# A change to a kernel

A Trainium2 kernel in raw Bass. Each change is traced through the code before it is run; then its result is given, and at the end why.

## The inputs

From the reference program:

~~~python
D_MODEL = 1024
BATCH = 1
SEQ = 256
DEPTH = 2
CHUNK = 64
HG_HEADS = 4
HG_DK = 128
HG_W = HG_HEADS * HG_DK
RET_HEADS = 4
RET_DK = 128
RET_DV = 256
RET_QK = RET_HEADS * RET_DK
RET_V = RET_HEADS * RET_DV
ML_HEADS = 4
ML_DK = 128
ML_DV = 256
ML_QK = ML_HEADS * ML_DK
ML_V = ML_HEADS * ML_DV
CONV_W = 4
D_FF = 4 * D_MODEL
EPS = 1e-6
GATE_CAP = 15.0
ROPE_BASE = 10000.0
N_EVEN = (DEPTH + 1) // 2
N_ODD = DEPTH // 2
EVEN_IN = 4 * HG_W + 2 * RET_QK + 2 * RET_V
EVEN_OUT = HG_W + RET_V
ODD_IN = 2 * ML_QK + 2 * ML_V + 2 * ML_HEADS
DEPTH_2 = 1
N_HEADS_ATTN = 8
HEAD_DIM = 64
ATTN_WIDTH = N_HEADS_ATTN * HEAD_DIM
MOBA_BLOCK = 256
MOBA_TOPK = 3
Q_CHUNK = 32
ROPE_THETA = 500000.0
ROT_DIM = HEAD_DIM // 4
CONV_WIDTH = 512
CONV_K = 3
N_BRANCH = 2
IN_COLS = 3 * ATTN_WIDTH + 3 * CONV_WIDTH + N_BRANCH * D_MODEL
N_GROUPS = 4
EXPERTS_PER_GROUP = 8
N_EXPERTS = N_GROUPS * EXPERTS_PER_GROUP
TOPK_IN_GROUP = 2
D_EXPERT = 512
MOE_BLOCK = 128
N_MOD = 6
def setup_inputs(seed=0):
    out = dict(first_inputs(seed))
    for name, value in second_inputs(seed + 1).items():
        if name != "x":
            out[name + "_2"] = value
    return out
def setup_inputs(seed=0):
    import zlib
    import numpy as np
    out = dict(_drawn_inputs(seed))
    spreads = {}
    factors = {'hg_lower_bound': 2.865,
     'od_conv_b': 6.742,
     'b_ada_2': 5.265,
     'g_norm1_2': 8.0,
     'g_norm2_2': 35.877,
     'g_q_2': 64.0,
     'g_k_2': 64.0,
     'conv_b_2': 64.0,
     'b_rg_2': 64.0,
     'b_re_2': 64.0,
     'w_pa_2': 3.709}
    for name, (base, spread) in spreads.items():
        noise = np.random.default_rng([zlib.crc32(name.encode()), seed]).standard_normal(out[name].shape)
        drawn = base * np.exp(spread * noise) if base else spread * noise
        out[name] = __import__('jax').numpy.asarray(drawn.astype(out[name].dtype))
    for name, factor in factors.items():
        out[name] = (out[name] * factor).astype(out[name].dtype)
    return out
~~~

## The kernel

This version passes the check below. Parts that the changes do not touch are left out, as marked.

~~~python
from contextlib import ExitStack
import numpy as np
import concourse.bass as bass
from concourse import mybir
F32 = mybir.dt.float32
ALU = mybir.AluOpType
ACT = mybir.ActivationFunctionType
AX = mybir.AxisListType
P = 128
T = 256
TT = T // P
D = 1024
KT = D // P
# ... lines 14 to 20 left out
AH, AD = 8, 64
NE, NG, EG, DE = 32, 4, 8, 512
# ... lines 23 to 44 left out
ADA = 6
C_ID = 0
C_TRI = C_ID + P
C_CAU = C_TRI + P
# ... lines 49 to 52 left out
C_ONE = C_FIRST + 8
C_PLACE = C_ONE + P
C_STEP = C_PLACE + 64
C_AHEAD = C_STEP + 8
C_KEEP = C_AHEAD + 64
# ... lines 58 to 81 left out
ADA_PARTS = 2
AR_END = 14592
CAP = 32
# ... lines 85 to 121 left out
    for tt in range(TT):
# ... lines 123 to 138 left out
        at = M_DEC + h * 3 * P
# ... lines 140 to 145 left out
    for tt in range(TT):
# ... lines 147 to 149 left out
def block_program(nc, A, out):
    ctx = ExitStack()
    with ctx:
        sems = {}
        def sem(name):
            if name not in sems:
                sems[name] = ctx.enter_context(nc.semaphore(name))
            return sems[name]
# ... lines 158 to 161 left out
        X = sb("x_rows", P, TT, D)
# ... lines 163 to 166 left out
        PR = sb("proj_rows", P, TT, 10 * NB)
# ... lines 168 to 171 left out
        CK = sb("constants", P, C_KEEP)
        GC = sb("g_cols", P, R_END)
        BC = sb("b_ada_cols", P, 48)
        MC = sb("mod_cols", P, 4, KT)
        GM = sb("gain_cols", P, 2, KT)
        ST = sb("stats", P, 256)
        HN = sb("head_gains", P, 128 + 256 + 256 + 128)
# ... lines 179 to 182 left out
        PS = ctx.enter_context(nc.psum_tensor("PS", [P, 8, NB], F32))
# ... lines 184 to 235 left out
        PRF = PR[:, :, :].rearrange("p a b -> p (a b)")
        AC = PRF[:, 2 * K1:5 * K1].rearrange("p (a b) -> p a b", a=ADA)
        AWH = [v.rearrange("p (k n) -> p k n", k=KT // ADA_PARTS)
# ... lines 239 to 241 left out
        def product_sums(b):
            m = SEVEN.index(b)
            home = PRF[:, 6 * K1:10 * K1] if layer_phase(b) in (1, 3) else W[:, SLOTS, :]
            t3, t2, t4 = [home[:, i * K1:(i + 1) * K1].rearrange("p (k n) -> p k n", k=4)
# ... lines 246 to 271 left out
        CWC, SEL, RK = [HN[:, i * TT * NE:(i + 1) * TT * NE].rearrange("p (t e) -> p t e", t=TT) for i in range(3)]
        XG = X[:, 0, :].rearrange("p (k t) -> p k t", k=KT)
# ... lines 274 to 279 left out
        RNDS = sb_i("rounds", P, 1)
        CS = ST[:, 104:112]
        IDN = CK[:, C_ID:C_ID + P]
        ONE = CK[:, C_ONE:C_ONE + P]
# ... lines 284 to 301 left out
        def rounds(eng):
            eng.wait_ge(sem("rounds"), 1)
# ... lines 304 to 349 left out
        def _(sp):
# ... lines 351 to 357 left out
            sp.dma_start(IDN, A["keep"][:, 0:P]).then_inc(sem("const_in"), 16)
            for tt in range(TT):
                sp.dma_start(X[:, tt, :], xv[:, tt, :]).then_inc(sem(f"x{tt}_in"), 16)
# ... lines 361 to 383 left out
            def ada_load(l, i):
                n = ADA * ADA_PARTS * l + i
                if i >= len(AWH):
                    sp.wait_ge(sem("ada_free"), n - len(AWH) + 1)
                k = slice(i % ADA_PARTS * (KT // ADA_PARTS), (i % ADA_PARTS + 1) * (KT // ADA_PARTS))
                src = n_type(A["w_ada_2"][0], n // ADA_PARTS * NB)[:, k, :]
                sp.dma_start(AWH[i % len(AWH)], src).then_inc(sem(f"ada{i % len(AWH)}_full"), 16)
# ... lines 391 to 466 left out
            for half in range(2):
                at = slice(half * NB, (half + 1) * NB)
                for tt in range(TT):
                    sp.wait_ge(sem(f"x_final{tt}"), half + 1)
                    sp.dma_start(out_v[:, tt, at], X[:, tt, at]).then_inc(sem("out_stored"), 16)
            sp.wait_ge(sem("out_stored"), 64)
        @block.gpsimd
        def _(pool):
# ... lines 475 to 513 left out
            t2 = PR[:, 1, 512:1024].rearrange("p (h d) -> p h d", h=8)
# ... lines 515 to 529 left out
            pool.sem_inc(sem("rope_done"), 1)
# ... lines 531 to 546 left out
        def _(pe):
            mm = nc.tensor.matmul
            def quad(bank, srcs):
                for j, s in enumerate(srcs):
                    last = nc.tensor.transpose(PS[:, bank, j * P:(j + 1) * P], s, IDN)
# ... lines 552 to 557 left out
            def keep_warm(bank, n):
                for _ in range(n):
                    mm(PS[:, bank, :], IDN, CK[:, 0:NB], start=True, stop=True)
            def open_rows(tt, halves=(0, 1)):
                for half in halves:
                    mm(PS[:, 2 * tt + half, :], IDN, X[:, tt, half * NB:(half + 1) * NB],
# ... lines 564 to 571 left out
            def proj_block(b, norm=None):
# ... lines 573 to 576 left out
                for tt in range(TT):
                    for k in range(KT):
# ... lines 579 to 582 left out
                        last = mm(PS[:, 2 * (n % 2) + tt, :], HT[:, k, tt * P:(tt + 1) * P], wn(s)[:, k, :],
                                  start=(k == 0), stop=(k == KT - 1))
                last.then_inc(sem("block_used"), 1)
                proj_n[0] += 1
            def seven_block(b, behind_first=None, ahead_of_last=None):
                s, n, m = slot_of(b), proj_n[0], SEVEN.index(b)
                w = wn(s)
                b11, t1, b21, b22 = w[:, 0:4, 0:T], w[:, 0:4, T:NB], w[:, 4:8, 0:T], w[:, 4:8, T:NB]
                t2, t3, t4 = product_sums(b)
# ... lines 592 to 594 left out
                def product(at, lhs, rhs, first):
                    for k in range(4):
                        last = mm(at, lhs[:, k, :], rhs[:, k, :], start=(first and k == 0), stop=(k == 3),
                                  skip_group_check=not first)
# ... lines 599 to 611 stand in the diff
                pe.wait_ge(sem("part_read"), 4 * m + 3)
                product(x, s3, t3, False).then_inc(sem("proj_part"), 1)
                product(z, HT[:, 4:8, 0:P], b21, True).then_inc(sem("proj_part"), 1)
# ... lines 615 to 630 stand in the diff
                pe.wait_ge(sem("y_rows"), 3 * l + 2)
                for j in range(2):
                    last = mm(PS[:, 2 + j, :], ONE, AC[:, 4 + j, :], start=True, stop=True)
                last.then_inc(sem("mod_raw"), 1)
            def out_block(b, lhs, k0, first, last_k, bank=0, mark=True, tile1=(), between=None):
                s = slot_of(b)
                pe.wait_ge(sem(f"slot{s}_full"), fulls(b))
                def step(tt, kk, n):
                    return mm(PS[:, bank + 2 * tt + n, :], lhs[:, k0 + kk, tt * P:(tt + 1) * P],
# ... lines 640 to 660 left out
            def idle_products(n, rhs):
                for _ in range(n):
                    mm(PS[:, 3, 0:rhs.shape[1]], IDN, rhs, start=True, stop=True)
            pe.wait_ge(sem("const_in"), 16)
            idle_products(3, IDN)
            pe.wait_ge(sem("row0_in"), 16)
            nc.tensor.transpose(PS[:, 0, 0:8], ROWS[0:8, 0:P], IDN[0:8, 0:8]).then_inc(sem("cols_ready"), 1)
            pe.wait_ge(sem("x0_in"), 16)
            idle_products(1, X[:, 0, 0:NB])
            tile_transposes(0, 0)
            idle_products(1, X[:, 0, 0:NB])
# ... lines 672 to 685 left out
            nc.tensor.transpose(PS[:, 4, 0:R_END], ROWS[0:R_END, 0:P], IDN[0:R_END, 0:R_END])
            nc.tensor.transpose(PS[:, 5, 0:48], ROWS[0:48, P:2 * P], IDN[0:48, 0:48])\
# ... lines 688 to 697 left out
            def level(n):
# ... lines 699 to 707 left out
                if n == 8:
                    for h in range(4):
                        last = mm(PS[:, bank, h * P:(h + 1) * P], k[:, h, 0:P], q[:, h, P:T],
                                  start=True, stop=True)
                else:
                    for tt in range(TT):
                        for h in range(4):
                            last = mm(PS[:, bank + tt, h * P:(h + 1) * P], k[:, h, tt * P:(tt + 1) * P],
# ... lines 716 to 728 left out
            for tt in range(TT):
                for h in range(4):
                    o = PS[:, 6 + tt, h * P:(h + 1) * P]
                    last = mm(o, SC[:, 4 * tt + h, :], PR[:, tt, 2 * NB + h * P:2 * NB + (h + 1) * P],
                              start=True, stop=(tt == 0))
                    if tt:
                        last = mm(o, S01[:, h, :], PR[:, 0, 2 * NB + h * P:2 * NB + (h + 1) * P],
# ... lines 736 to 752 left out
            def scores(lhs, waits):
                for h in range(4):
                    pe.wait_ge(sem(waits[h][0]), waits[h][1])
                    mm(PS[:, 4 + h, 0:T], lhs[:, 4 + h, 0:P], lhs[:, h, 0:T], start=True, stop=True)
# ... lines 757 to 765 stand in the diff
                        for i, (left, st) in enumerate(parts):
                            last = mm(o, left, PR[:, st, v], start=(i == 0), stop=(i == len(parts) - 1))
                        if dens is not None:
                            for i, (left, st) in enumerate(parts):
                                last = mm(dens[:, tt, h:h + 1], left, ONE[:, 0:1],
# ... lines 771 to 782 left out
            def seven_up(l, g):
# ... lines 784 to 786 left out
                b11, t1, b21, b22 = w[:, 0:4, 0:T], w[:, 0:4, T:NB], w[:, 4:8, 0:T], w[:, 4:8, T:NB]
                t2, t3, t4 = product_sums(b)
# ... lines 789 to 791 left out
                def product(at, cols, rows, first):
                    for j in range(2):
                        for k in range(4):
                            last = mm(at[:, j * P:(j + 1) * P], cols[:, k, j * P:(j + 1) * P], rows[:, k, :],
                                      start=(first and j == 0 and k == 0), stop=(k == 3), skip_group_check=True)
                    return last
                pe.wait_ge(sem(f"slot{s}_full"), fulls(b))
                if g >= 2:
# ... lines 800 to 808 stand in the diff
                pe.wait_ge(sem("part_read"), 4 * m + 3)
# ... lines 810 to 816 stand in the diff
                s = slot_of(base)
                pe.wait_ge(sem(f"slot{s}_full"), fulls(base))
                for tt in range(TT):
                    for j in range(4):
                        if tt == 0 and j == 3:
                            tile_transposes(norm, 1)
                        for k in range(KT):
# ... lines 824 to 826 left out
                            last = mm(PS[:, 4 + j // 2, at:at + P], wn(s)[:, k, j * P:(j + 1) * P],
                                      HT[:, k, tt * P:(tt + 1) * P], start=(tt == 0 and j % 2 == 0 and k == 0),
                                      stop=(k == KT - 1), skip_group_check=True)
# ... lines 830 to 834 left out
                def product(bank, g, lhs, k0, rows, rhs):
                    for i in range(2):
                        last = mm(PS[:, bank, :], lhs[:, k0 + i, rows], rhs[:, i, :],
# ... lines 838 to 865 left out
            for k in range(KT):
                for g in range(2):
                    last = mm(PS[32 * g:32 * g + 4, 7, g * T:(g + 1) * T], WG[:, k, 4 * g:4 * g + 4], HT[:, k, :],
                              start=(k == 0), stop=(k == KT - 1), tile_position=(0, 32 * g))
# ... lines 870 to 924 left out
            pe.wait_ge(sem("at_exp"), 2 * AH)
# ... lines 926 to 932 left out
            for tt in range(TT):
                for h in range(AH):
                    o = PS[:, 6 + tt, h * AD:(h + 1) * AD]
                    v = slice(1024 + h * AD, 1024 + (h + 1) * AD)
                    for st in range(tt + 1):
                        last = mm(o, APT[:, 3 * h + tt + st, :], PR[:, st, v], start=(st == 0), stop=(st == tt))
# ... lines 939 to 968 left out
            def router(tt):
                for i, k in enumerate((0, 4, 1, 5, 2, 6, 3, 7)):
                    columns_ready(5, tt, k)
                    last = mm(PS[:, 2, tt * 64:tt * 64 + NG + NE], HT[:, k, tt * P:(tt + 1) * P], WR[:, k, :],
                              start=(i == 0), stop=(i == KT - 1), skip_group_check=True)
# ... lines 974 to 982 left out
            pe.wait_ge(sem("x_new"), 15)
            open_rows(1, (1,))
# ... lines 985 to 997 stand in the diff
                        last = mm(PS[:, 6 + dt // 4, (dt % 4) * P:(dt % 4 + 1) * P], XN[:, tt, dt * P:(dt + 1) * P],
                                  SEL1[:, tt, :, :], start=(tt == 0), stop=(tt == TT - 1))
                    if dt % 4 == 3:
                        last.then_inc(sem("ex_gather"), 1)
            def scatter(half, last_quad=False):
                for tt in range(TT):
                    last = mm(PS[:, 2 * tt + half, :], SWT[:, tt * P:(tt + 1) * P], YSB[:, half * NB:(half + 1) * NB],
# ... lines 1005 to 1007 left out
            def quad_of_experts(q, r):
# ... lines 1009 to 1016 left out
                for kind in range(2):
# ... lines 1018 to 1020 left out
                    for k in range(KT):
                        if kind == 0:
                            pe.wait_ge(sem(("ex_xg0", "ex_xg1")[k // 4]), 4 * n + k % 4 + 1)
                        for x in range(GRP):
                            w = moe_slot(q * QB + kind * GRP + x).rearrange("p (k n) -> p k n", k=KT)
                            last = mm(PS[CAP * x:CAP * (x + 1), 4 + kind, :], XG[:, k, CAP * x:CAP * (x + 1)],
                                      w[:, k, :], start=(k == 0), stop=(k == KT - 1), tile_position=(0, CAP * x))
# ... lines 1028 to 1036 left out
                for j in range(4):
                    last = nc.tensor.transpose(PS[:, 4, j * P:(j + 1) * P], HIDR[:, j * P:(j + 1) * P], IDN)
                last.then_inc(sem("ex_T"), 1)
                pe.wait_ge(sem("ex_weights"), n + 1)
                for tt in range(TT):
                    last = nc.tensor.transpose(PS[:, 5, tt * P:(tt + 1) * P],
                                               SELW[:, tt, :, :].rearrange("p e c -> p (e c)"), IDN)
# ... lines 1044 to 1050 left out
                for half in range(2):
# ... lines 1052 to 1058 left out
                    else:
                        pe.wait_ge(sem(("ex_xg0", "ex_xg1")[half]), 4 * n + 8)
# ... lines 1061 to 1082 left out
        def _(act):
            a = nc.scalar.activation
            chain = [0]
            def link(ins):
                chain[0] += 1
                ins.then_inc(sem("act_step"), 1)
                act.wait_ge(sem("act_step"), chain[0])
# ... lines 1090 to 1101 left out
            def part(b, i):
                m, bank = SEVEN.index(b), part_bank(b)
                at = (0, 512, T, 768)[i]
                src = PS[:, bank + 1, T:NB] if i == 1 else PS[:, bank, 0:T]
                act.wait_ge(sem("proj_part"), 5 * m + i + 1)
                a(part_rows(b)[:, at:at + T], src, ACT.Copy).then_inc(sem("part_read"), 1)
# ... lines 1108 to 1124 left out
            def stream_square(n, i):
                tt, at, to = PIECES[i]
                act.wait_ge(sem("x_new"), 3 * (n - 1) + i + 1)
                a(XN[:, tt, at], X[:, tt, at], ACT.Square, scale=D ** -0.5, accum_out=ST[:, to:to + 1])\
# ... lines 1129 to 1131 left out
            a(XN[:, 0, :], X[:, 0, :], ACT.Square, scale=D ** -0.5, accum_out=ST[:, 0:1]).then_inc(sem("x_sq"), 1)
# ... lines 1133 to 1135 left out
            for half, to in ((LEFT, 1), (RIGHT, 4)):
                a(XN[:, 1, half], X[:, 1, half], ACT.Square, scale=D ** -0.5, accum_out=ST[:, to:to + 1])\
                    .then_inc(sem("x_sq"), 1)
            act.wait_ge(sem("lb_shifted"), 1)
            a(LB, LB, ACT.Exp).then_inc(sem("lb_exp"), 1)
# ... lines 1141 to 1168 left out
            def level_exp(n):
                act.wait_ge(sem("hg_diff"), n)
                a(EX[(n - 1) % 2], EX[(n - 1) % 2], ACT.Exp).then_inc(sem("hg_exp"), 1)
            for b, levels in ((4, (1, 2, 3, 4)), (5, (5, 6)), (6, (7, 8)), (7, ())):
                at = B_EV_IN + b
                if b > 4:
# ... lines 1175 to 1177 left out
                    part(at, 2)
                    for n in levels:
# ... lines 1180 to 1187 stand in the diff
                    level_exp(3)
                    part(at, 3)
# ... lines 1190 to 1209 left out
            def high_half(n, tt):
                act.wait_ge(sem("gm_ready"), n - 3)
                act.wait_ge(sem("xT_ready"), 4 * n + 2 * tt + 2)
                for k in range(4, KT):
                    a(HT[:, k, tt * P:(tt + 1) * P], PS[:, 5 + 2 * tt, (k - 4) * P:(k - 3) * P],
                      ACT.Identity, bias=MC[:, 2 * (n - 4), k:k + 1], scale=GM[:, n - 4, k:k + 1])\
# ... lines 1216 to 1295 left out
            act.sem_inc(sem("gates_taken"), 1)
            link(a(GF[:, 1, :], GF[:, 1, :], ACT.Exp, scale=-GCAP))
# ... lines 1298 to 1310 left out
            a(GR[:, 6, :], GR[:, 5, :], ACT.Exp, scale=-1.0).then_inc(sem("gates_done"), 1)
# ... lines 1312 to 1317 left out
            a(HBW, HBW, ACT.Exp, scale=-1.0).then_inc(sem("wexp"), 1)
# ... lines 1319 to 1349 left out
            for q in range(4):
                tt, half = q // 2, q % 2
                act.wait_ge(sem("qk_T_raw"), q + 1)
                a(T2[:, 4 * half:4 * half + 4, tt * P:(tt + 1) * P],
# ... lines 1354 to 1359 stand in the diff
                a(AS[:, h, P:3 * P], AS[:, h, P:3 * P], ACT.Exp, bias=ST[:, 40 + h:41 + h], scale=AD ** -0.5,
                  accum_out=ST[:, 56 + h:57 + h]).then_inc(sem("at_exp"), 1)
            part(IN[5], 0)
# ... lines 1363 to 1377 stand in the diff
                act.wait_ge(sem("at_pT_raw"), q + 1)
                a(APT[:, 4 * q:4 * q + 4, :], PS[:, 4 + q % 4, :].rearrange("p (h t) -> p h t", h=4), ACT.Copy)\
# ... lines 1380 to 1408 left out
                      PS[:, 4 + 2 * tt + half, :].rearrange("p (h t) -> p h t", h=4), ACT.Copy)\
                        .then_inc(sem("mg_T"), 1)
# ... lines 1411 to 1420 stand in the diff
                    a(XG[:, k, :], PS[:, 6, k * P:(k + 1) * P], ACT.Identity, bias=MC[:, 2, k:k + 1],
                      scale=GM[:, 1, k:k + 1]).then_inc(sem("ex_xg0"), 1)
            def quad_of_experts(n, last_quad):
                act.wait_ge(sem("block_used"), n * QB + (B_MOE + GRP))
                a(SGU, PS[:, 4, :], ACT.Silu).then_inc(sem("ex_silu"), 1)
                act.wait_ge(sem("ex_T"), n + 1)
                a(HIDT, PS[:, 4, :].rearrange("p (k t) -> p k t", k=4), ACT.Copy).then_inc(sem("ex_hT"), 1)
# ... lines 1428 to 1433 stand in the diff
            n_rounds = rounds(act)
            with act.If(n_rounds > 1):
                with act.Fori(1, n_rounds) as r:
                    take_gather(r * QUADS)
# ... lines 1438 to 1440 left out
            for half in range(2):
                act.wait_ge(sem(f"moe_half{half}"), n_rounds * TT)
                a(X[:, 0, half * NB:(half + 1) * NB], PS[:, half, :], ACT.Copy).then_inc(sem("x_final0"), 1)
        @block.vector
        def _(dve):
            v = nc.vector
            chain = [0]
            def link(ins):
                chain[0] += 1
                ins.then_inc(sem("dve_step"), 1)
                dve.wait_ge(sem("dve_step"), chain[0])
            def tell(ins, name, value):
                ins.then_inc(sem(name), 1)
                dve.wait_ge(sem(name), value)
# ... lines 1455 to 1459 left out
            def scaled_by_rows(tt):
                rstd()
                rows = X[:, tt, :].rearrange("t (p k) -> t k p", k=KT)
                for half in range(2):
                    v.tensor_scalar(XN[:, tt, half * NB:(half + 1) * NB].rearrange("t (k p) -> t k p", k=4),
                                    rows[:, 4 * half:4 * half + 4, :], ST[:, tt:tt + 1], None, ALU.mult)\
                        .then_inc(sem("xn_ready"), 1)
            def scaled_rows(tt):
                rstd()
                for at in (slice(0, NB), slice(NB, D)):
                    v.tensor_scalar(XN[:, tt, at], X[:, tt, at], ST[:, tt:tt + 1], None, ALU.mult)\
# ... lines 1471 to 1504 left out
            def added(r, tt, at, count):
                tell(v.scalar_tensor_tensor(X[:, tt, at], (GY if r % 2 else XN)[:, tt, at], ST[:, 2 + tt:3 + tt],
                                            X[:, tt, at], ALU.mult, ALU.add), "x_new", 3 * r + count)
            def second_added(r):
# ... lines 1509 to 1511 left out
                dve.sem_inc(sem("res_done"), 1)
# ... lines 1513 to 1524 left out
            def row_halves(b):
# ... lines 1526 to 1533 left out
                link(v.tensor_tensor(s2, s1, a11, ALU.subtract))
                link(v.tensor_tensor(s3, a11, a21, ALU.subtract))
                v.tensor_tensor(s4, a12, s2, ALU.subtract).then_inc(sem("row_sums"), 1)
            def col_sums(b):
                m, s = SEVEN.index(b), slot_of(b)
                w = wn(s)
                b11, b12, b22 = w[:, 0:4, 0:T], w[:, 0:4, T:NB], w[:, 4:8, T:NB]
                t2, t3, _ = product_sums(b)
                dve.wait_ge(sem(f"slot{s}_full"), fulls(b))
# ... lines 1543 to 1552 stand in the diff
                if m:
                    dve.wait_ge(sem("proj_part"), 5 * m - 1)
                v.tensor_tensor(t4, wn(slot_of(b))[:, 4:8, 0:T], t2, ALU.subtract).then_inc(sem("col_sums"), 1)
            def part_sums(b, cols):
# ... lines 1557 to 1561 left out
                tell(v.tensor_tensor(PR[:, 1, cols + T:cols + NB], c[:, NB:NB + T], c[:, NB + T:2 * NB], ALU.add),
                     "part_sum", m + 1)
            def column_modulation(l):
# ... lines 1565 to 1567 left out
                link(v.tensor_tensor(MC[:, 2 * l:2 * l + 2, :].rearrange("p a b -> p (a b)"), PS[:, 7, 0:16],
# ... lines 1569 to 1575 left out
            def head_norm(src, sq, groups, width, g, gate, tmp, name, value, gate_at=None):
                v.tensor_reduce(ST[:, 16:16 + groups], sq, AX.X, ALU.add).then_inc(sem("sums_ready"), 1)
# ... lines 1578 to 1583 left out
                for tt in range(TT):
                    tell(v.tensor_tensor(gate[tt], gate[tt], tmp[:, tt * half:(tt + 1) * half, :], ALU.mult),
                         name + "_half", 2 * (value - 1) + tt + 1)
                dve.sem_inc(sem(name), 1)
# ... lines 1588 to 1593 left out
            tell(v.tensor_tensor(LB, LB, midb(BO, 3), ALU.subtract), "lb_shifted", 1)
            transposed(1, GC[:, R_G:R_G + 8])
            row_halves(B_EV_IN)
            col_sums(B_EV_IN + 1)
# ... lines 1598 to 1604 left out
            col_sums(B_EV_IN + 2)
# ... lines 1606 to 1610 left out
            tell(v.tensor_tensor(F, F, midb(BO, 2), ALU.add), "hg_f", 1)
# ... lines 1612 to 1693 left out
            col_sums(B_EV_IN + 9)
# ... lines 1695 to 1704 left out
            for h in range(4):
                dve.wait_ge(sem("score_raw"), h + 1)
                tell(v.tensor_tensor(PT[:, h, :], PS[:, 4 + h, 0:3 * P],
                                     MX[:, M_DEC + h * 3 * P:M_DEC + (h + 1) * 3 * P], ALU.mult), "score_p", h + 1)
# ... lines 1709 to 1715 left out
            def hidden_sums(l, g):
# ... lines 1717 to 1720 left out
                link(v.tensor_tensor(S3[:, at, :], a11, a21, ALU.subtract))
                link(v.tensor_tensor(a21, a21, a22, ALU.add))
                link(v.tensor_tensor(S2[:, at, :], a21, a11, ALU.subtract))
                v.tensor_tensor(S4[:, at, :], a12, S2[:, at, :], ALU.subtract).then_inc(sem("hid_sums"), 1)
            def weight_sums(l, base, g):
# ... lines 1726 to 1731 left out
                b11, b12, b21, b22 = w[:, 0:2, 0:NB], w[:, 0:2, NB:D], w[:, 2:4, 0:NB], w[:, 2:4, NB:D]
                link(v.tensor_tensor(T3W[e], b22, b12, ALU.subtract))
                link(v.tensor_tensor(b12, b12, b11, ALU.subtract))
                link(v.tensor_tensor(T2W[e], b22, b12, ALU.subtract))
                v.tensor_tensor(T4W[e], b21, T2W[e], ALU.subtract).then_inc(sem("w_sums"), 1)
            def up_sums(l, g):
# ... lines 1738 to 1743 left out
                tell(v.tensor_tensor(HID[:, 4 * g + 2:4 * g + 4, P:T], c[:, 4:6, :], c[:, 6:8, :], ALU.add),
                     "part_sum", m + 1)
# ... lines 1746 to 1758 stand in the diff
                dve.wait_ge(sem("y_p1"), l + 1)
                dve.wait_ge(sem("y_part"), p0 + 2)
# ... lines 1761 to 1766 left out
                tell(v.tensor_tensor(XN[:, 0, RIGHT], XN[:, 0, RIGHT], PS[:, 4, :], ALU.add), "y_rows", 3 * l + 1)
# ... lines 1768 to 1771 left out
                tell(v.tensor_tensor(XN[:, 1, RIGHT], YA1, PS[:, 3, :], ALU.add), "y_rows", 3 * l + 2)
# ... lines 1773 to 1775 left out
                tell(v.tensor_tensor(XN[:, 1, LEFT], YA1, PS[:, 6, :], ALU.add), "y_rows", 3 * l + 3)
# ... lines 1777 to 1782 left out
                else:
                    for i, g in enumerate((GC[:, R_G1:R_G1 + 8], BC[:, 40:48])):
                        tell(v.scalar_tensor_tensor(GM[:, i, :], MC[:, 2 * i + 1, :], 1.0, g, ALU.add, ALU.mult),
                             "gm_ready", i + 1)
                    gain, shift = GM[:, 0, :], MC[:, 0, :]
# ... lines 1788 to 1792 left out
            def mlp(l, base):
# ... lines 1794 to 1796 left out
                col_sums(base + 1)
                last_sum(base + 1)
                for g in range(1, NGRP):
                    if g < NGRP - 1:
                        col_sums(base + g + 1)
# ... lines 1802 to 1809 left out
                for g in range(2, NGRP):
                    weight_sums(l, base, g)
                    for i in range(ADA_PARTS * (g - 2) + 1, min(ADA_PARTS * (g - 1) + 1, ADA * ADA_PARTS)):
# ... lines 1813 to 1816 left out
            col_sums(B_OD_IN + 1)
# ... lines 1818 to 1846 left out
            dve.sem_inc(sem("conv_sum"), 1)
# ... lines 1848 to 1856 left out
            dve.sem_inc(sem("wexp_in"), 1)
# ... lines 1858 to 1929 left out
            dve.sem_inc(sem("qk_ready"), 1)
# ... lines 1931 to 1954 left out
            dve.wait_ge(sem("at_exp"), 2 * AH)
# ... lines 1956 to 1983 left out
            dve.sem_inc(sem("pa_taken"), 1)
# ... lines 1985 to 1988 left out
            for half in range(2):
# ... lines 1990 to 1994 left out
                tell(v.tensor_tensor(ga[half], ga[half], gb[half], ALU.add), "merged", half + 1)
            def gated_residual(i, tt, at, name, count):
# ... lines 1997 to 1999 left out
                tell(v.tensor_tensor(X[:, tt, at], X[:, tt, at], XN[:, tt, at], ALU.add), "x_new", 13 + i)
# ... lines 2001 to 2004 left out
            transposed(0, GM[:, 1, :], MC[:, 2, :])
            scaled_by_rows(1)
            transposed(1, GM[:, 1, :], MC[:, 2, :])
            dve.wait_ge(sem("router_raw"), 1)
            scratch = PRF[:, 2 * BW + D:2 * BW + 2 * D]
            L = scratch[:, 0:TT * (NG + NE)].rearrange("p (t n) -> p t n", t=TT)
            link(v.tensor_tensor(L, PS[:, 2, 0:128].rearrange("p (t n) -> p t n", t=2)[:, :, 0:NG + NE],
                                 midb(RB[:, :], TT), ALU.add))
            dve.sem_inc(sem("router_taken"), 1)
            gl = L[:, :, 0:NG]
            el = L[:, :, NG:NG + NE].rearrange("p t (g e) -> p t g e", g=NG)
# ... lines 2016 to 2021 left out
            def ranks(x, width, at):
                other = x.unsqueeze(2).to_broadcast([P, TT, width, width])
                own = x.unsqueeze(3).to_broadcast([P, TT, width, width])
                ahead = CK[:, C_AHEAD:C_AHEAD + 64].rearrange("p (a b) -> p a b", a=8)[:, 0:width, 0:width]
                by = st(at, TT, width, width)
                link(v.tensor_tensor(by, other, own, ALU.subtract))
                link(v.tensor_tensor(by, by, ahead.unsqueeze(1).to_broadcast([P, TT, width, width]), ALU.is_ge))
                rank = st(at + TT * width * width, TT, width)
                link(v.tensor_reduce(rank, by, AX.X, ALU.add))
                return rank
            hg = st(0, TT, NG)
            link(v.tensor_scalar(hg, ranks(gl, NG, 16), 0.5, None, ALU.is_lt))
            sel = st(64, TT, EG, NG)
            link(v.tensor_tensor(sel, el.rearrange("p t g e -> p t e g"),
                                 hg.unsqueeze(2).to_broadcast([P, TT, EG, NG]), ALU.mult))
            le = st(128, TT, EG)
            link(v.tensor_reduce(le, sel, AX.X, ALU.add))
            h1, h2, both = st(144, TT, EG), st(160, TT, EG), st(176, TT, EG)
            rank = ranks(le, EG, 192)
            link(v.tensor_scalar(both, rank, 1.5, None, ALU.is_lt))
            def by_expert(x):
                return x.unsqueeze(2).to_broadcast([P, TT, NG, EG])
            of_group = hg.unsqueeze(3).to_broadcast([P, TT, NG, EG])
            def table(t):
                return t.rearrange("p t (g e) -> p t g e", g=NG)
            tell(v.tensor_tensor(table(SEL), of_group, by_expert(both), ALU.mult), "chosen", 1)
            link(v.tensor_reduce(ST[:, 64:66], gl, AX.X, ALU.max))
            tell(v.tensor_tensor(ST[:, 72:80].rearrange("p (t g) -> p t g", t=TT), gl, colb(ST[:, 64:66], NG),
                                 ALU.subtract), "r_rows", 1)
            PLACE = CK[:, C_PLACE:C_PLACE + CAP].unsqueeze(1).unsqueeze(1).to_broadcast([P, TT, GRP, CAP])
            def of_quad(table, i):
                return table[:, :, bass.ds(i * GRP, GRP)].unsqueeze(3).to_broadcast([P, TT, GRP, CAP])
# ... lines 2054 to 2073 stand in the diff
            link(v.tensor_tensor(ST[:, 102:104], ST[:, 102:104], ST[:, 100:102], ALU.mult))
            link(v.reciprocal(ST[:, 102:104], ST[:, 102:104]))
            link(v.tensor_tensor(ST[:, 98:100], ST[:, 98:100], ST[:, 102:104], ALU.mult))
            link(v.tensor_tensor(h1, h1, colb(ST[:, 102:104], EG), ALU.mult))
            link(v.tensor_tensor(h2, h2, colb(ST[:, 98:100], EG), ALU.mult))
            link(v.tensor_tensor(h1, h1, h2, ALU.add))
            link(v.tensor_tensor(table(CWC), of_group, by_expert(h1), ALU.mult))
# ... lines 2081 to 2091 stand in the diff
                v.tensor_tensor(HIDR.rearrange("s (k p) -> s p k", k=4), SGU.rearrange("s (p k) -> s p k", k=4),
                                PS[:, 5, :].rearrange("s (p k) -> s p k", k=4), ALU.mult).then_inc(sem("ex_hid"), 1)
                if not last_quad:
# ... lines 2095 to 2098 left out
                if not last_quad:
                    weights(n + 1, i + 1)
                    take_gather(n + 1)
# ... lines 2102 to 2104 left out
                v.tensor_tensor(YSB[:, NB:D], PS[:, 7, :], GA[:, 1, NB:D], ALU.mult).then_inc(sem("ex_y1"), 1)
            def next_round(r):
                v.tensor_scalar(RK, RK, -float(CAP), None, ALU.add).then_inc(sem("next_places"), 1)
# ... lines 2108 to 2114 stand in the diff
            next_round(0)
            n_rounds = rounds(dve)
            with dve.If(n_rounds > 1):
                with dve.Fori(1, n_rounds) as r:
                    weights(r * QUADS, 0)
                    take_gather(r * QUADS)
# ... lines 2121 to 2124 left out
            for half in range(2):
                dve.wait_ge(sem(f"moe_half{half}"), n_rounds * TT)
                v.tensor_copy(X[:, 1, half * NB:(half + 1) * NB], PS[:, 2 + half, :]).then_inc(sem("x_final1"), 1)
# ... lines 2128 to 2146 left out
~~~

## The check

Each version is built for the chip and then run in the instruction-level simulator with its race detector on. The run must end, and the outputs must be finite and agree with the reference within bounds. A version can fail by a data race, a semaphore race, a deadlock, NaN or inf, wrong values, a read of memory that it has not written, or a refusal by the build. The simulator fills memory that was never written with NaN and refuses most reads of bytes that still belong to an earlier tile.

## Change 1, to the kernel above

~~~diff
--- before.py
+++ after.py
@@ -599,13 +599,14 @@
                     return last
                 pe.wait_ge(sem(f"slot{s}_full"), fulls(b))
                 pe.wait_ge(sem("row_sums"), 1 + layer_phase(b))
-                pe.wait_ge(sem("col_sums"), 2 * m + 1)
+                pe.wait_ge(sem("col_sums"), 3 * m + 1)
                 pe.wait_ge(sem("proj_taken"), n - 1)
                 product(x, HT[:, 0:4, 0:P], b11, True).then_inc(sem("proj_part"), 1)
                 if behind_first:
                     behind_first()
                 product(y, s1, t1, True).then_inc(sem("proj_part"), 1)
                 pe.wait_ge(sem("part_read"), 4 * m + 1)
+                pe.wait_ge(sem("col_sums"), 3 * m + 2)
                 product(x, s2, t2, False).then_inc(sem("proj_part"), 1)
                 pe.wait_ge(sem("part_read"), 4 * m + 2)
                 product(y, s4, b22, False)
@@ -615,16 +616,14 @@
                 if ahead_of_last:
                     ahead_of_last()
                 pe.wait_ge(sem("part_read"), 4 * m + 4)
-                pe.wait_ge(sem("col_sums"), 2 * m + 2)
+                pe.wait_ge(sem("col_sums"), 3 * m + 3)
                 product(x, HT[:, 4:8, P:T], t4, False).then_inc(sem("block_used"), 1)
                 proj_n[0] += 1
             def column_modulation(l):
                 pe.wait_ge(sem("ada_free"), ADA * ADA_PARTS * (l + 1))
-                for i in range(2):
-                    sums = AC[:, 2 * i:2 * i + 2, :].rearrange("q a b -> q (a b)")
-                    by_k = sums.rearrange(("q (k p) -> q k p", "q (p k) -> q k p")[l], k=KT)
-                    for k in range(KT):
-                        last = mm(PS[:, 7, 8 * i + k:8 * i + k + 1], by_k[:, k, :], ONE[:, 0:1],
+                for j in range(4):
+                    for n in range(4):
+                        last = mm(PS[:, 7, 4 * j + n:4 * j + n + 1], AC[:, j, n * P:(n + 1) * P], ONE[:, 0:1],
                                   start=True, stop=True)
                 last.then_inc(sem("mod_raw"), 1)
             def row_modulation(l):
@@ -757,9 +756,10 @@
                     mm(PS[:, 4 + h, T:T + P], lhs[:, 4 + h, P:T], lhs[:, h, P:T], start=True, stop=True)\
                         .then_inc(sem("score_raw"), 1)
             def values(col, n, dens=None, tile0=None):
-                pe.wait_ge(sem("score_p"), 4 * n)
                 for tt in range(TT):
                     for h in range(4):
+                        if tt == 0:
+                            pe.wait_ge(sem("score_p"), 4 * (n - 1) + h + 1)
                         v = slice(col + h * RV_D, col + (h + 1) * RV_D)
                         o = PS[:, 4 + 2 * tt + h // 2, (h % 2) * RV_D:(h % 2 + 1) * RV_D]
                         parts = [(PT[:, h, 0:P], 0)] if tt == 0 else [(PT[:, h, P:2 * P], 0), (PT[:, h, 2 * P:3 * P], 1)]
@@ -800,9 +800,10 @@
                     pe.wait_ge(sem("hid_relu"), relus(l, g - 2))
                 product(x, b11, HT[:, 0:4, 0:P], True).then_inc(sem("proj_part"), 1)
                 pe.wait_ge(sem("row_sums"), 1 + layer_phase(b))
-                pe.wait_ge(sem("col_sums"), 2 * m + 1)
+                pe.wait_ge(sem("col_sums"), 3 * m + 1)
                 product(y, t1, s1, True).then_inc(sem("proj_part"), 1)
                 pe.wait_ge(sem("part_read"), 4 * m + 1)
+                pe.wait_ge(sem("col_sums"), 3 * m + 2)
                 product(x, t2, s2, False).then_inc(sem("proj_part"), 1)
                 pe.wait_ge(sem("part_read"), 4 * m + 2)
                 product(y, b22, s4, False)
@@ -810,7 +811,7 @@
                 product(x, t3, s3, False).then_inc(sem("proj_part"), 1)
                 product(z, b21, HT[:, 4:8, 0:P], True).then_inc(sem("proj_part"), 1)
                 pe.wait_ge(sem("part_read"), 4 * m + 4)
-                pe.wait_ge(sem("col_sums"), 2 * m + 2)
+                pe.wait_ge(sem("col_sums"), 3 * m + 3)
                 product(x, t4, HT[:, 4:8, P:T], False).then_inc(sem("block_used"), 1)
             def mlp(l, base, norm):
                 tile_transposes(norm, 0)
@@ -985,13 +986,18 @@
             pe.wait_ge(sem("router_taken"), 1)
             open_rows(1, (0,))
             keep_warm(5, 1)
+            mm(PS[:, 5, 0:384], IDN, CK[:, 0:384], start=True, stop=True)
             pe.wait_ge(sem("chosen"), 1)
-            mm(PS[:, 4, 0:NE], CK[:, C_CAU:C_CAU + P], SEL[:, 0, :], start=True, stop=True)
-            mm(PS[:, 4, NE:2 * NE], ONE, SEL[:, 0, :], start=True, stop=False)
-            mm(PS[:, 4, NE:2 * NE], CK[:, C_CAU:C_CAU + P], SEL[:, 1, :], start=False, stop=True)\
+            def counted(at, lhs, tt, **when):
+                return mm(at.rearrange("p (a e) -> p a e", e=NE), lhs, SEL[:, tt, :].unsqueeze(1).to_broadcast([P, 4, NE]),
+                          **when)
+            counted(PS[:, 4, 0:P], CK[:, C_CAU:C_CAU + P], 0, start=True, stop=True)
+            counted(PS[:, 4, P:2 * P], ONE, 0, start=True, stop=False)
+            counted(PS[:, 4, P:2 * P], CK[:, C_CAU:C_CAU + P], 1, start=False, stop=True)\
                 .then_inc(sem("places_raw"), 1)
-            mm(PS[:, 5, 0:NE], ONE, SEL[:, 0, :], start=True, stop=False)
-            mm(PS[:, 5, 0:NE], ONE, SEL[:, 1, :], start=False, stop=True).then_inc(sem("places_raw"), 1)
+            counted(PS[:, 5, 0:P], ONE, 0, start=True, stop=False)
+            counted(PS[:, 5, 0:P], ONE, 1, start=False, stop=True).then_inc(sem("places_raw"), 1)
+            mm(PS[:, 7, 0:P], IDN, CK[:, 0:P], start=True, stop=True)
             def gather():
                 for dt in range(KT):
                     for tt in range(TT):
@@ -1180,8 +1186,8 @@
                         level_exp(n)
                     part(at, 3)
                 else:
+                    part(at, 0)
                     level_exp(1)
-                    part(at, 0)
                     part(at, 1)
                     level_exp(2)
                     part(at, 2)
@@ -1354,6 +1360,7 @@
                   PS[:, 4 + q, :].rearrange("p (h t) -> p h t", h=4), ACT.Copy).then_inc(sem("qk_T"), 1)
             finish(IN[3], 3 * NB)
             parts(IN[4])
+            link(a(ST[:, 104:105], ST[:, 192:193], ACT.Exp))
             def logit_exps(h):
                 a(AS[:, h, 0:P], AS[:, h, 0:P], ACT.Exp, bias=ST[:, 32 + h:33 + h], scale=AD ** -0.5,
                   accum_out=ST[:, 48 + h:49 + h]).then_inc(sem("at_exp"), 1)
@@ -1363,15 +1370,13 @@
             part(IN[5], 1)
             finish(IN[4], 4 * NB)
             act.wait_ge(sem("at_max"), 1)
-            for h in range(2):
+            logit_exps(0)
+            part(IN[5], 2)
+            for h in range(1, 4):
                 logit_exps(h)
-            part(IN[5], 2)
-            for h in range(2, 4):
-                logit_exps(h)
+            part(IN[5], 3)
             act.wait_ge(sem("at_max"), 2)
-            logit_exps(4)
-            part(IN[5], 3)
-            for h in range(5, AH):
+            for h in range(4, AH):
                 logit_exps(h)
             finish(IN[5], 5 * NB)
             for q in range(6):
@@ -1411,10 +1416,6 @@
             for i in range(3):
                 stream_square(5, i)
             shifted_norm(5)
-            act.wait_ge(sem("r_rows"), 1)
-            a(ST[:, 80:88], ST[:, 72:80], ACT.Exp).then_inc(sem("r_exp"), 1)
-            act.wait_ge(sem("r_rows"), 2)
-            a(ST[:, 98:100], ST[:, 96:98], ACT.Exp).then_inc(sem("r_exp"), 1)
             def take_gather(n):
                 act.wait_ge(sem("ex_gather"), n * 2 + 1)
                 for k in range(4):
@@ -1428,6 +1429,10 @@
                 if not last_quad:
                     take_gather(n + 1)
             take_gather(0)
+            act.wait_ge(sem("r_rows"), 1)
+            a(ST[:, 80:88], ST[:, 72:80], ACT.Exp).then_inc(sem("r_exp"), 1)
+            act.wait_ge(sem("r_rows"), 2)
+            a(ST[:, 98:100], ST[:, 96:98], ACT.Exp).then_inc(sem("r_exp"), 1)
             with act.Fori(0, QUADS - 1) as i:
                 quad_of_experts(i, False)
             quad_of_experts(QUADS - 1, True)
@@ -1543,10 +1548,10 @@
                 if m:
                     dve.wait_ge(sem("proj_part"), 5 * m - 4)
                 link(v.tensor_tensor(t3, b22, b12, ALU.subtract))
+                tell(v.tensor_tensor(b12, b12, b11, ALU.subtract), "col_sums", 3 * m + 1)
                 if m:
                     dve.wait_ge(sem("proj_part"), 5 * m - 2)
-                link(v.tensor_tensor(t2, t3, b11, ALU.add))
-                tell(v.tensor_tensor(b12, b12, b11, ALU.subtract), "col_sums", 2 * m + 1)
+                tell(v.tensor_tensor(t2, t3, b11, ALU.add), "col_sums", 3 * m + 2)
             def last_sum(b):
                 m = SEVEN.index(b)
                 t2, _, t4 = product_sums(b)
@@ -1746,13 +1751,18 @@
             def ada_sums(l, i):
                 buf, n = i % len(AWH), ADA * ADA_PARTS * l + i
                 dve.wait_ge(sem(f"ada{buf}_full"), 16 * (ADA * ADA_PARTS // len(AWH) * l + i // len(AWH) + 1))
-                acc, part = AC[:, i // ADA_PARTS, :], i % ADA_PARTS
+                j, part = i // ADA_PARTS, i % ADA_PARTS
+                acc, rows = AC[:, j, :], AWH[buf]
+                if l and j < 4:
+                    pair = AC[:, j - j % 2:j - j % 2 + 2, :].rearrange("q a b -> q (a b)")
+                    acc = pair.rearrange("q (k p) -> q k p", k=KT)[:, :, 64 * (j % 2):64 * (j % 2) + 64]
+                    rows = rows.rearrange("q i (p k) -> q i k p", k=KT)
                 for k in range(KT // ADA_PARTS):
                     c = CS[:, part * (KT // ADA_PARTS) + k:part * (KT // ADA_PARTS) + k + 1]
                     if part == 0 and k == 0:
-                        link(v.tensor_scalar(acc, AWH[buf][:, k, :], c, None, ALU.mult))
+                        link(v.tensor_scalar(acc, rows[:, k], c, None, ALU.mult))
                     else:
-                        link(v.scalar_tensor_tensor(acc, AWH[buf][:, k, :], c, acc, ALU.mult, ALU.add))
+                        link(v.scalar_tensor_tensor(acc, rows[:, k], c, acc, ALU.mult, ALU.add))
                 dve.sem_inc(sem("ada_free"), 1)
             def mlp_seam(l, base):
                 p0, r = 6 * l, 2 * l + 1
@@ -2054,20 +2064,22 @@
             def places(i):
                 v.tensor_tensor(SEL1, PLACE, of_quad(RK, i), ALU.is_equal).then_inc(sem("ex_places"), 1)
             dve.wait_ge(sem("places_raw"), 1)
-            link(v.tensor_tensor(RK, PS[:, 4, 0:2 * NE].rearrange("p (t e) -> p t e", t=TT), SEL, ALU.mult))
+            link(v.tensor_tensor(RK, PS[:, 4, 0:2 * P].rearrange("p (t e) -> p t e", t=TT)[:, :, 0:NE], SEL, ALU.mult))
             places(0)
             dve.wait_ge(sem("places_raw"), 2)
             link(v.tensor_reduce(ST[:, 0:1], PS[:, 5, 0:NE], AX.X, ALU.max))
-            link(v.tensor_scalar(ST[:, 4:12], CK[:, C_STEP:C_STEP + T // CAP], ST[:, 0:1], None, ALU.is_lt))
-            link(v.tensor_reduce(ST[:, 1:2], ST[:, 4:12], AX.X, ALU.add))
-            link(v.tensor_copy(RNDS[:, :], ST[:, 1:2]))
-            dve.sem_inc(sem("rounds"), 1)
             link(v.tensor_reduce(ST[:, 66:68], le, AX.X, ALU.max))
             link(v.tensor_scalar(h1, rank, 0.5, None, ALU.is_lt))
             link(v.scalar_tensor_tensor(le, h1, -BIG, le, ALU.mult, ALU.add))
             link(v.tensor_reduce(ST[:, 68:70], le, AX.X, ALU.max))
             tell(v.tensor_tensor(ST[:, 96:98], ST[:, 68:70], ST[:, 66:68], ALU.subtract), "r_rows", 2)
             link(v.tensor_tensor(h2, both, h1, ALU.subtract))
+            def take_gather(n):
+                dve.wait_ge(sem("ex_gather"), n * 2 + 2)
+                for k in range(4):
+                    v.tensor_scalar(XG[:, 4 + k, :], PS[:, 7, k * P:(k + 1) * P], GM[:, 1, 4 + k:5 + k],
+                                    MC[:, 2, 4 + k:5 + k], ALU.mult, ALU.add).then_inc(sem("ex_xg1"), 1)
+            take_gather(0)
             dve.wait_ge(sem("r_exp"), 2)
             link(v.tensor_reduce(ST[:, 100:102], ST[:, 80:88].rearrange("p (t g) -> p t g", t=TT), AX.X, ALU.add))
             link(v.tensor_scalar(ST[:, 102:104], ST[:, 98:100], 1.0, None, ALU.add))
@@ -2081,11 +2093,6 @@
             def weights(n, i):
                 dve.wait_ge(sem("ex_places"), n + 1)
                 v.tensor_tensor(SELW, SEL1, of_quad(CWC, i), ALU.mult).then_inc(sem("ex_weights"), 1)
-            def take_gather(n):
-                dve.wait_ge(sem("ex_gather"), n * 2 + 2)
-                for k in range(4):
-                    v.tensor_scalar(XG[:, 4 + k, :], PS[:, 7, k * P:(k + 1) * P], GM[:, 1, 4 + k:5 + k],
-                                    MC[:, 2, 4 + k:5 + k], ALU.mult, ALU.add).then_inc(sem("ex_xg1"), 1)
             def quad_of_experts(n, i, last_quad):
                 dve.wait_ge(sem("ex_silu"), n + 1)
                 dve.wait_ge(sem("block_used"), n * QB + (B_MOE + 2 * GRP))
@@ -2108,7 +2115,10 @@
                 dve.wait_ge(sem("next_places"), r + 1)
                 places(0)
             weights(0, 0)
-            take_gather(0)
+            link(v.tensor_scalar(ST[:, 4:12], CK[:, C_STEP:C_STEP + T // CAP], ST[:, 0:1], None, ALU.is_lt))
+            link(v.tensor_reduce(ST[:, 1:2], ST[:, 4:12], AX.X, ALU.add))
+            link(v.tensor_copy(RNDS[:, :], ST[:, 1:2]))
+            dve.sem_inc(sem("rounds"), 1)
             with dve.Fori(0, QUADS - 1) as i:
                 quad_of_experts(i, i, False)
             quad_of_experts(QUADS - 1, QUADS - 1, True)
~~~

### Trace

1. The hunks in order:
   - PE `seven_block`: `col_sums` thresholds go from 2 to 3 per block, with a new wait before the `t2` product.
   - PE `column_modulation`: operand slices of AC, bank 7 columns 0..15.
   - PE `values`: `score_p` is waited per head.
   - PE `seven_up`: `col_sums` thresholds.
   - PE router seam: filler matmuls on banks 5 and 7, and counts four times as wide on banks 4 and 5.
   - ACT: `part(at, 0)` goes ahead of `level_exp(1)`; a new Exp from ST 192 to ST 104; logit order; `r_exp` goes behind `take_gather(0)`.
   - DVE: `col_sums` order; `ada_sums` layout; strided RK source; `rounds` later; `take_gather(0)` earlier.

2. `col_sums` counts. DVE gives `3*m + 1` on b12, `3*m + 2` on t2, and one plain increment in `last_sum`, so three per block. For m=0 they are 1, 2, 3; for m=1, 4, 5, 6; for m=7, 22, 23, 24. PE waits 3m+1 before `product(y, s1, t1)`, 3m+2 before `s2, t2`, and 3m+3 before `t4`. `seven_up` has the same three. All increments come from one engine in queue order, so no threshold can be met by another set.

3. Do the reordered sums keep their values? t3 = b22-b12 is linked before b12 is overwritten by b12-b11. t2 = t3+b11 uses neither changed operand. b12 lies in the new block's slot, already covered by the `slot..._full` wait, so moving its write above `proj_part >= 5*m - 2` does not touch bytes read for block m-1. The t2 write still follows that wait. PE's first product reads only b11. Can the split hang? For m=1, DVE waits for `proj_part` 3, the t2 product of m=0, which needs `col_sums` 2, given already. Closed.

4. `column_modulation`, layer 0. The old column 8i+k took pair columns k*128 onward. The new 4j+n with j=2i+1, n=2 gives 8i+6 and AC[:, j, 256:384], which is k=6 of the pair. Equal.

5. Layer 1. The old operand was pair[8p+k]. Now `rows` maps a 512-wide row to (k=8, p=64), element 8p+k, and `acc` is [P, 8, 64] at k*128 + 64*(j%2) + p. For j=1, p=3, k=5: source pair index 512+29=541, which is 8*67+5, stored at 5*128+67. PE reads column 5 there. The shapes match for `rows[:, k]`, with k 0..3. For j of 4 and 5 nothing changes, so `row_modulation` is intact. Chunk j=0 now also writes part of AC[:, 1]. Layer 0's values there were read before `mod_raw`, which precedes DVE's modulation result. Whether another tenant of that PR range is live at chunk 0 but not at chunk 2 is in left-out lines.

6. `values`. `score_p` waits are 1..4 for n=1 and 5..8 for n=2. Does PE enter a bank DVE still reads? Heads 0 and 1 write bank 4, after score_p 1, when `PS[:, 4, ...]` has been read. Heads 2 and 3 write bank 5, read under score_p 2. tt=1 uses banks 6 and 7 after score_p 4. While DVE reads bank 7 (head 3), PE is on banks 4 and 5. PT[:, h] is complete at its own count. The bank of `dens` is left out.

7. Router seam. `counted` gives 4*32=128 columns from a zero-step moving operand. `PS[:, 4, P:2*P]` opens with start=True after the first range is complete, and its second matmul adds onto set bits. DVE takes columns 0:32 and 128:160, the same sums as before. The 384-column filler fits CK, since `keep_warm` reads 512. Is bank 7 being read when the last filler writes it? Its readers are the tile 1 normalisation copies, and `router(1)` passed `columns_ready(5, tt, k)` for every k first. Bank 5 fillers follow the same point and precede the counts on one queue. The Trainium skill's PSUM page says matmuls start and complete in program order.

8. `take_gather(0)` on DVE before `r_exp`. It waits for `ex_gather` 2. PE's gather needs `places_raw` and `ex_places`, both supplied earlier by PE and `places(0)`. ACT's `take_gather(0)` needs `ex_gather` 1 only, then r_rows 1 and 2, both issued by DVE before its gather. No ring forms. XG lies over X tile 0. DVE still writes it only after the gather, which is behind PE's `open_rows` of that tile.

9. `rounds` later. ST[:, 0:1] must survive: the intervening writes to ST are 66:70, 96:104 and 80:88. None touches column 0. ST 4:12 is likewise free. The increment comes after `weights(0, 0)`, whose wait is `ex_places` 1, and before DVE's loop. Nothing DVE waits for in between needs `rounds`. Bank 5's count is read before DVE's `ex_xg1`, which PE waits for in kind 0 before writing bank 5.

10. ACT logit order. `at_max` 1 already covered heads 0..3. `part(IN[5], 3)` now precedes `at_max` 2; it needs only PE's z product, gated by part_read 4m+3, which part 2 gives. That removes the dependency of `part(IN[5], 3)` on `at_max` 2. `at_exp` still totals 16 for the PE and DVE waits.

11. `part(at, 0)` before `level_exp(1)`. It needs PE's first product of block 4, incremented ahead of `behind_first`. A hang would require PE or DVE to need hg_exp 1 before supplying that product. PE's and DVE's order there is left out, so this stays a possible risk without a shown cycle.

12. The new Exp. ST[:, 104:105] is CS column 0. Its readers are `ada_sums`, all before ada_free 24, and PE's modulation and `gm_ready` follow those. ACT passes `gm_ready` in `high_half` before the third block's projections, so no later reader loses it. Nobody printed reads the result. The source, ST[:, 192:193], has no writer in the printed lines. Columns of ST up to 256 exist, and the writer of 192, if any, is left out. If the column were unwritten the simulator would refuse the read; the printed lines settle neither way.

13. Forecast: counts, layouts and banks all close. The riskiest new access is the read of ST 192, followed by the block 4 reordering on ACT. For the accesses that can be traced, the riskiest is the bank 7 filler, closed by `columns_ready(5, tt, k)`. With no failure shown, passing is the likelier result.

Verdict before the run: it passes the check (chance of passing: 77 in 100).

### Result

The version passed the check. It also gave the right result on a Trainium2 chip.

## Why change 1 passed

A near version failed with a data race:

~~~text
PsumBankConflict: PSUM bank conflict (core 0): DVE READ(PS) and the earlier PE WRITE(PS) both use PSUM bank 5, partitions 0-31, and nothing orders them: the earlier instruction is PE instruction #2500 and engine DVE is only synchronized with PE instructions through #2499.
Prior Instruction I-3999 :  PE Matmult out=[dt.float32@PS_set+2816:[[4096, 128], [1, 128]]] in=[dt.float32@constants_set:[[1584, 128], [1, 128]], dt.float32@constants_set:[[1584, 128], [1, 128]]] start_tensor_calc=True stop_tensor_calc=True tile_size=(128, 128) tile_position=(0, 0) 
[cut]
~~~

From that version to this one:

~~~diff
--- before.py
+++ after.py
@@ -998,5 +998,5 @@
             counted(PS[:, 5, 0:P], ONE, 0, start=True, stop=False)
             counted(PS[:, 5, 0:P], ONE, 1, start=False, stop=True).then_inc(sem("places_raw"), 1)
-            mm(PS[:, 5, T:T + P], IDN, CK[:, 0:P], start=True, stop=True)
+            mm(PS[:, 7, 0:P], IDN, CK[:, 0:P], start=True, stop=True)
             def gather():
                 for dt in range(KT):
~~~

The tightest place is the last added filler. It follows `counted(PS[:, 5, 0:P], ONE, 1, ...).then_inc(sem("places_raw"), 1)`, so DVE's `dve.wait_ge(sem("places_raw"), 2)` does not cover it. DVE then reads `PS[:, 5, 0:NE]`.

In the near version the filler wrote `PS[:, 5, T:T + P]`. Element 5*512+256 is the message's `PS_set+2816`. The columns are disjoint from DVE's 0..31 but the bank is the same, and the message says DVE is synchronized with PE only through #2499 while the write is #2500. The likely read is the `tensor_reduce` into `ST[:, 0:1]`; the message names no DVE instruction. The PSUM page states the rule: guard by bank and quadrant, not by address.

`mm(PS[:, 7, 0:P], ...)` keeps this version right. DVE's next printed read of bank 7 is `take_gather(0)`, behind `dve.wait_ge(sem("ex_gather"), n * 2 + 2)`. PE gives that increment after the filler, on matmuls, which the page says complete in program order. Earlier reads of bank 7 end before `columns_ready(5, tt, k)` lets the router run; its body is left out. The other bank 5 fillers precede the increment, so `places_raw` 2 covers them. The chip run agreed.

The trace in hindsight. The forecast was right. Step 7 decided it, and step 13 named the bank 7 filler as the riskiest traceable access. Step 7 closed only the earlier readers of bank 7. It did not say that this filler stands behind the second `places_raw` increment, nor that `ex_gather` 2 orders the next bank 7 read behind the filler; step 8 names that wait but uses it to rule out a ring and to put DVE's write of XG after the gather. Step 10 is false in one detail: `part(IN[5], 3)` waits for `proj_part` 5m+4, which is the increment on `product(x, s3, t3, False)`, not on the z product that gives 5m+5. The x product is the one directly behind the `part_read` 4m+3 wait, so the conclusion of step 10 stands. Step 7 rests on left-out lines for `columns_ready`, and steps 5, 6, 11 and 12 leave doubts on such lines. The pass shows that ST column 192 did not bring NaN or an unwritten read, that the ACT order around `level_exp(1)` does not hang, and that the AC layout and the bank of `dens` met no conflict.

To carry over. When a filler matmul is placed after the matmul that carries a semaphore increment, check that no other engine released by that increment accesses the filler's PSUM bank before a later wait covers the filler, even at disjoint columns.
